# Transformer layer with two attention branches, a 32-expert top-4 mixture, layer norms

A Trainium2 kernel in Tile, and a series of changes to it. Each change is traced through the code, then its result is given.

After attention, a first layer norm and a router, the kernel loops over 32 experts: `up_proj`, `swiglu` and `down` run per expert on PE, ACT and DVE, and `combine` adds each gated result into the four PSUM tiles `acc[t][k]`. Weights are fetched on the SP queue in the order of `items`; the first `SMALL` items use ten slot tiles of 16 KiB per partition, and later ones are taken in pairs into five `ww` tiles, pair `i // 2` going to `big[i // 2 % 5]`. `D_sb`, which carries a `down` result from PSUM to `combine`, has one buffer, while `GT` and `aT` have two. Experts with more than 64 tokens are finished by `overflow` at iteration `OVER`, and `last_combine` adds the last expert before the second layer norm reads `acc`. Tile derives all semaphores and lets a new tile take its bytes only after every access to the old one.

## The inputs

The reference program's inputs, by name, type and shape:

~~~text
x: float32 [1, 256, 1024]
w_in: float32 [1, 1024, 4360]
b_forget: float32 [1, 8]
sink: float32 [1, 2, 4]
w_proj_swa: float32 [1, 512, 1024]
w_proj_fox: float32 [1, 512, 1024]
w_out: float32 [1, 1024, 1024]
ln1_g: float32 [1, 1024]
ln1_b: float32 [1, 1024]
w_router: float32 [1, 1024, 32]
b_router: float32 [1, 32]
w_gate_up: float32 [1, 32, 1024, 2048]
b_gate_up: float32 [1, 32, 2048]
w_down: float32 [1, 32, 1024, 1024]
b_down: float32 [1, 32, 1024]
ln2_g: float32 [1, 1024]
ln2_b: float32 [1, 1024]
~~~

## The kernel

This version passes the check below. Parts that the changes do not touch are left out, as marked.

~~~python
import math
from contextlib import ExitStack
import numpy as np
import concourse.bass as bass
import concourse.tile as tile
from concourse import mybir
from concourse.bass import ds
F32 = mybir.dt.float32
F32R = mybir.dt.float32r
I32 = mybir.dt.int32
AF = mybir.ActivationFunctionType
OP = mybir.AluOpType
AX = mybir.AxisListType
ET = mybir.EngineType
PSUM = bass.MemoryType.PSUM
P = 128
D = 1024
T = 256
NE = 32
CAP = 64
NEXTRA = T // CAP - 1
NSLOT = 16
OVER = 12
REST = 10
SMALL = 20
EPS = 1e-5
ALPHA = 2.0 ** 0.25
BIG = 1.0e30
QA, KA, VA, QF, KF, VF, FL, GA, GF, WIN = 0, 512, 640, 768, 1280, 1792, 2304, 2312, 3336, 4360
def layer(tc, x, w_in, b_forget, sink, w_proj_swa, w_proj_fox, w_out, ln1_g, ln1_b, w_router, b_router,
# ... lines 31 to 33 left out
    w_gate_up, w_down = w_gate_up[0], w_down[0]
    pe, act, dve, pool, sp = nc.tensor, nc.scalar, nc.vector, nc.gpsimd, nc.sync
    def row_bcast(ap, n):
        return bass.AP(tensor=ap.tensor, offset=ap.offset, ap=[[0, P], [1, n]])
    with ExitStack() as ctx:
        per = ctx.enter_context(tc.tile_pool(name="per", bufs=1))
        slot_of = [4, 5, 1, 0, 7, 8, 2, 3, 9, 6]
        small = ExitStack()
        slots = {i: small.enter_context(tc.tile_pool(name=f"slot{i}", bufs=1, side="right")) for i in reversed(slot_of)}
        ctx.enter_context(tc.manual_schedule())
        def slot_tile(i, dt=F32):
            return slots[i].tile([P, 4096], dt, name="w", tag="w")
        h_perm = per.tile([P, 2, 8, P], F32, name="h_perm")
        ident = per.tile([P, P], F32, name="ident")
        bT = per.tile([P, 8, 2, NE], F32, name="bT")
        iota_s = per.tile([P, CAP], F32, name="iota_s")
        posm = per.tile([P, 2, NE], F32, name="posm")
        gate = per.tile([P, 2, NE], F32, name="gate")
        novf = per.tile([1, 1], I32, name="novf")
        oexp = per.tile([1, NSLOT], I32, name="oexp")
        ooff = per.tile([P, NSLOT], F32, name="ooff")
        cnt = per.tile([P, NE], F32, name="cnt")
        ones = per.tile([P, P], F32, name="ones")
        eps = per.tile([P, 1], F32, name="eps")
        gcol = per.tile([P, 2, 8], F32, name="gcol")
        warm = per.tile([P, 1], F32, name="warm")
        tri = per.tile([P, P], F32, name="tri")
        alpha_i = per.tile([P, P], F32, name="alpha_i")
        gb = per.tile([P, 2, D], F32, name="gb")
        top = per.tile([P, 2, 8], F32, name="top")
        mask = per.tile([P, 2, NE], F32, name="mask")
        sel = per.tile([P, 2, 4, NE], F32, name="sel")
        def carve(tl, state, shape):
            n = int(np.prod(shape))
            v = tl[:, state[0]:state[0] + n]
            state[0] += n
            assert state[0] <= 4096
            names = "abcd"[:len(shape)]
            if len(shape) > 1:
                v = v.rearrange("p (" + " ".join(names) + ") -> p " + " ".join(names),
                                **{k: s for k, s in zip(names, shape)})
            return v
        flip = [0]
        def evac(dst, src, scale=None):
            flip[0] ^= 1
            if flip[0]:
                act.activation(dst, src, AF.Copy, scale=1.0 if scale is None else scale)
            elif scale is None:
                dve.tensor_copy(dst, src)
            else:
                dve.tensor_scalar(dst, src, scale, None, op0=OP.mult)
        def table(func):
            act.activation(warm, eps, func)
        def split(hi, lo, src):
            act.activation(hi, src, AF.Copy)
            dve.tensor_tensor(lo, src, hi.bitcast(F32), op=OP.subtract)
        items = [("G", 0, q) for q in range(4)]
        for e in range(1, NE):
            items += [("G", e, q) for q in range(4)] + [("D", e - 1, q) for q in range(2)]
        items += [("D", NE - 1, q) for q in range(2)]
        where, nxt, big = {}, [0], []
        def fetch(kind, e, q, r, n=1, steps=1):
            src, m = (w_gate_up, 2) if kind == "G" else (w_down, 4)
            src = src[e].rearrange("a (p c) n -> p (a c) n", c=8)[:, m * q:m * q + m * n, :]
            dst, k = r.rearrange("p (c n) -> p c n", c=m * n), m * n // steps
            for i in range(0, m * n, k):
                sp.dma_start(dst[:, i:i + k], src[:, i:i + k])
        def fetch_last(r):
            src, dst = w_down[NE - 1].rearrange("(p c) n -> p c n", c=8), r.rearrange("p (c n) -> p c n", c=8)
            for c0 in (0, 2, 4):
                sp.dma_start(dst[:, c0:c0 + 2], src[:, c0:c0 + 2])
            for k, c0, c1 in ((0, 6, 8), (1, 6, 7), (1, 7, 8)):
                ks = slice(512 * k, 512 * k + 512)
                sp.dma_start(dst[:, c0:c1, ks], src[:, c0:c1, ks])
        def big_tile():
            return big[nxt[0] // 2 % 5].tile([P, 2 * 4096], F32, name="ww", tag="ww")
        def load_next(n=1):
            while n > 0 and nxt[0] < len(items):
                i = nxt[0]
                kind, e, q = items[i]
                if i < SMALL:
                    where[kind, e, q] = slot_tile(slot_of[i % 10])
                    fetch(kind, slice(e, e + 1), q, where[kind, e, q])
                    m = 1
                else:
                    if not big:
                        small.close()
                        for u in reversed(range(5)):
                            big.append(ctx.enter_context(tc.tile_pool(name=f"two{u}", bufs=1, side="right")))
                        big.reverse()
                    r = big_tile()
                    where[kind, e] = r
                    for a in range(2):
                        where[kind, e, q + a] = r[:, 4096 * a:4096 * a + 4096]
                    if i + 2 < len(items):
                        fetch(kind, slice(e, e + 1), q, r, 2, 4 if i + 8 >= len(items) else 1)
                    else:
                        fetch_last(r)
                    m = 2
                nxt[0] += m
                n -= m
# ... lines 135 to 149 left out
        with tc.tile_pool(name="hd", bufs=1) as hd:
            x_sb = hd.tile([P, 2, D], F32, name="x_sb")
            for t in range(2):
                sp.dma_start(x_sb[:, t], x[t * P:(t + 1) * P])
            wr = hd.tile([P, 8, NE], F32, name="wr")
            brt = hd.tile([P, NE], F32, name="brt")
            lnr = hd.tile([16, P], F32, name="lnr")
            SUBS = [[(KA, 128)], [(VA, 128), (FL, 8)], [(QA, 128), (QA + 256, 128)], [(QA + 128, 128), (QA + 384, 128)]]
# ... lines 158 to 160 left out
            def load_in(i):
                r = waits[i % 3 if i < 12 else i % 2]
                n = sum(m for _, m in SUBS[i])
                raws[i] = []
                o = 0
                for n0, m in SUBS[i]:
                    dst = r[:, 8 * o:8 * (o + m)].rearrange("p (c n) -> p c n", n=m)
                    sp.dma_start(dst, w_in_v[:, :, n0:n0 + m])
                    raws[i].append(dst)
                    o += m
            p2_ctx = ExitStack()
            with ExitStack() as at_ctx:
                at_pool = ExitStack()
                at = at_pool.enter_context(tc.tile_pool(name="at", bufs=1))
                pjp = at_ctx.enter_context(tc.tile_pool(name="pj", bufs=2, space=PSUM))
                scp = at_ctx.enter_context(tc.tile_pool(name="sc", bufs=3, space=PSUM))
                tpp = at_ctx.enter_context(tc.tile_pool(name="tp", bufs=3, space=PSUM))
# ... lines 178 to 187 left out
                bfb = at.tile([P, 8], F32, name="bfb")
                sp.dma_start(bfb, row_bcast(b_forget, 8))
                snk = at.tile([P, 8], F32, name="snk")
                sp.dma_start(snk, row_bcast(sink, 8))
                dve.tensor_scalar(tri, jp, 0.0, None, op0=OP.is_ge)
                neg1 = at.tile([P, P], F32R, name="neg1")
                act.activation(neg1, ones, AF.Copy, scale=-1.0)
                odd = at.tile([P, 2], F32, name="odd")
                bgu = s8[:2 * NE, 0:1024]
                for k in range(2):
                    sp.dma_start(bgu[NE * k:NE * k + NE], b_gate_up[0][:, 1024 * k:1024 * k + 1024])
                v = at.tile([P, 2, 640], F32, name="v")
                cau = at.tile([P, 2, P], F32, name="cau")
                swa = at.tile([P, 3, P], F32, name="swa")
# ... lines 202 to 211 left out
                LF = at.tile([P, 2, 2, P], F32, name="S", bufs=2)
                pool.memset(LF, 0.0)
                x_v = x_sb.rearrange("p t (i c) -> p t c i", c=8)
                def turn_x(t, c0):
                    pt = (tpp if t else pjp).tile([P, 4, P], F32, name="tp" if t else "pj")
                    for c in range(4):
                        pe.transpose(pt[:, c, :], x_v[:, t, c0 + c, :], ident)
                    cs = slice(c0, c0 + 4)
                    split(xh[:, cs, t * P:(t + 1) * P], xl[:, cs, t * P:(t + 1) * P], pt)
                hls = {}
                def split_in(i, parts=(0, 1)):
                    if i >= len(SUBS):
                        return
                    n = sum(m for _, m in SUBS[i])
                    if i not in hls:
                        tl = slot_tile(1 + i % 3, F32R)
                        hls[i] = [tl[:, 8 * n * k:8 * n * (k + 1)].rearrange("p (c n) -> p c n", n=n) for k in (0, 1)]
                    for q in parts:
                        cs = slice(4 * q, 4 * q + 4)
                        for k, r in enumerate(raws[i]):
                            m = r.shape[2]
                            if i in (2, 3):
                                split(*[a[:, cs].rearrange("p c (g k e) -> p c g k e", k=2, e=64)[:, :, :, k, :]
                                        for a in hls[i]], r[:, cs].rearrange("p c (g e) -> p c g e", e=64))
                            else:
                                split(*[a[:, cs, 128 * k:128 * k + m] for a in hls[i]], r[:, cs])
                    if 1 in parts and i != 11:
                        nx = i + 3 if i < 11 else i + 2
                        if nx < len(SUBS):
                            load_in(nx)
                def projT(i, dst, scale=None):
                    hi, lo = hls[i]
                    n = hi.shape[2] // P
                    pt = pjp.tile([P, 2, T], F32, name="pj")
                    for j in range(n):
                        cs = slice(j * P, (j + 1) * P)
                        for c in range(8):
                            pe.matmul(pt[:, j, :], hi[:, c, cs], xh[:, c, :], start=c == 0, stop=False)
                            pe.matmul(pt[:, j, :], hi[:, c, cs], xl[:, c, :], start=False, stop=False)
                            pe.matmul(pt[:, j, :], lo[:, c, cs], xh[:, c, :], start=False, stop=c == 7)
                    evac(dst, pt if n > 1 else pt[:, 0], scale)
                def projN(i, dst):
                    hi, lo = hls[i]
                    n = hi.shape[2]
                    pt = pjp.tile([P, 2, 256], F32, name="pj")
                    for t in range(2):
                        ts = slice(t * P, (t + 1) * P)
                        for c in range(8):
                            pe.matmul(pt[:, t, :n], xh[:, c, ts], hi[:, c, :], start=c == 0 and t == 0, stop=False)
                            pe.matmul(pt[:, t, :n], xh[:, c, ts], lo[:, c, :], start=False, stop=False)
                            pe.matmul(pt[:, t, :n], xl[:, c, ts], hi[:, c, :], start=False, stop=c == 7 and t == 1)
                    for d, c0, c1 in dst:
                        evac(d, pt[:, :, c0:c1])
                fl = at.tile([P, 2, 8], F32, name="fl")
# ... lines 266 to 276 left out
                lf = at.tile([P, 2, 8], F32, name="lf")
                z, az, e1, u1, ln_u, d1, m1 = [at.tile([P, 2, 8], F32, name=f"lf{i}") for i in range(7)]
# ... lines 279 to 294 left out
                cum = at.tile([P, 2, 384], F32R, name="cum")
                cq = at.tile([P, 2, 8], F32, name="cq")
                def cums():
                    pt = tpp.tile([P, 2, T], F32, name="tp")
                    for hh in range(2):
                        for b in range(2):
                            pe.matmul(pt[:, hh, b * P:b * P + P], LF[:, b, hh, :], tri, start=not hh and not b, stop=False)
                        pe.matmul(pt[:, hh, P:], LF[:, 0, hh, :], ones, start=False, stop=hh > 0)
                    hi = at.tile([P, 2, T], F32R, name="S", bufs=2)
                    act.activation(hi, pt, AF.Copy)
                    even = hi.bitcast(F32)
                    lo = at.tile([P, 2, T], F32, name="PT")
# ... lines 307 to 311 left out
                    pq = tpp.tile([P, 2, 8], F32, name="tp")
# ... lines 313 to 320 left out
                nsnk = at.tile([P, 8], F32, name="nsnk")
                dve.tensor_scalar(nsnk, snk, -1.0, None, op0=OP.mult)
                st, PTs = {}, {}
                PTb.append(at.tile([P, 2, 384], F32, name="PT"))
                def scores(i):
# ... lines 326 to 328 left out
                    sc = [scp.tile([P, 384], F32, name="sc") for _ in range(2)]
# ... lines 330 to 339 left out
                    S = at.tile([P, 2, 384], F32, name="S", bufs=2)
                    mx = at.tile([P, 2, 2], F32, name="mx", bufs=2)
                    sm = at.tile([P, 2, 2], F32, name="sm", bufs=2)
# ... lines 343 to 362 left out
                    if not fox:
                        es = at.tile([P, 2, 2], F32, name="es", bufs=2)
# ... lines 365 to 373 left out
                def transposes(i):
                    S, PT = st[i], PTb[i % 2]
                    for s in range(2):
                        pt = tpp.tile([P, 384], F32, name="tp")
                        for b in range(3):
                            pe.transpose(pt[:, b * P:(b + 1) * P], S[:, s, b * P:(b + 1) * P], ident)
                        act.activation(PT[:, s], pt, AF.Copy)
                    PTs[i] = PT
                def pv(i):
                    fox, j = divmod(i, 4)
                    PT = PTs[i]
                    yt = tpp.tile([P, T], F32, name="tp")
                    for b, (o0, o1, c0) in enumerate(((0, 256, 0), (128, 256, 256))):
                        for s in range(2):
                            vc = 128 + 64 * (2 * j + s) if fox else 64 * s
                            pe.matmul(yt[64 * s:64 * s + 64, o0:o1], v[:, b, vc:vc + 64],
                                      PT[:, s, c0:c0 + o1 - o0], start=b == 0, stop=b == 1)
                    split(yh[:, fox, j], yl[:, fox, j], yt)
                hl, more2 = {}, []
                def split_u(u):
# ... lines 394 to 403 left out
                    else:
                        w_r = p2.tile([P, 2, 512], F32R, name="w_r", bufs=5)
# ... lines 406 to 409 left out
                for i in range(10):
# ... lines 411 to 422 left out
                    if i == 0:
                        pt = tpp.tile([P, 8, 2 * NE], F32, name="tp")
# ... lines 425 to 447 left out
                    if i == 8:
                        at_pool.close()
                        p2 = p2_ctx.enter_context(tc.tile_pool(name="p2", bufs=1))
# ... lines 451 to 458 left out
            xp = ctx.enter_context(tc.tile_pool(name="xp", bufs=2, space=PSUM))
            gp = ctx.enter_context(tc.tile_pool(name="gp", bufs=2, space=PSUM))
            accp = ctx.enter_context(tc.tile_pool(name="acc", bufs=1, space=PSUM))
            def acc_tiles():
                return [[accp.tile([P, 512], F32, name=f"acc{t}{k}") for k in range(2)] for t in range(2)]
            wb = hd.tile([P, 8, NE], F32, name="wb")
            gnat = hd.tile([P, 2, 8], F32, name="gnat")
            sums = hd.tile([P, 2, NE], F32, name="sums")
            lower = acc_tiles()
            banks = {(0, n0): lower[n0 // 2][n0 % 2] for n0 in range(4)}
            for i in range(2):
                banks[1, i] = gp.tile([P, 512], F32, name="G")
                banks[1, 2 + i] = xp.tile([P, 512], F32, name="X")
            def mix_lo(n0):
                ns = slice(2 * n0, 2 * n0 + 2)
                dve.tensor_tensor(xl[:, ns], raw_f[:, ns], xh[:, ns].bitcast(F32), op=OP.subtract)
# ... lines 475 to 501 left out
            mv = hd.tile([P, 2, 2], F32, name="mv")
            stt = [hd.tile([P, 2, 6], F32, name=f"stt{t}") for t in range(2)]
            rs = hd.tile([P, 2], F32, name="rs")
            nm = hd.tile([P, 2], F32, name="nm")
            OH0 = hd.tile([P, 2, 2, CAP], F32, name="OH0")
            tix = hd.tile([P, 2, 8], mybir.dt.uint32, name="tix")
            iota_e = hd.tile([P, NE], F32, name="iota_e")
            lgN = hd.tile([P, 2, NE], F32, name="lgN")
            shf = hd.tile([P, 2, NE], F32, name="shf")
            pool.iota(iota_e, pattern=[[1, NE]], base=0, channel_multiplier=0, allow_small_or_imprecise_dtypes=True)
            def out_proj(c, t, k):
                ts = slice(t * P, (t + 1) * P)
                hi, lo = hl[16 + 2 * c + k]
                for a, w in ((xh, hi), (xh, lo), (xl, hi)):
                    pe.matmul(po[t][k], a[:, c, ts], w, start=c == 0 and a is xh and w is hi, stop=c == 7 and a is xl)
            def residual(t, k):
                ks = slice(512 * k, 512 * k + 512)
                dve.scalar_tensor_tensor(r[:, t, ks], r[:, t, ks], ALPHA, po[t][k], op0=OP.mult, op1=OP.add)
                dve.bn_stats(stt[t][:, k], r[:, t, ks])
                if k:
                    dve.bn_aggr(mv[:, t], stt[t])
                    act.activation(rs[:, t:t + 1], mv[:, t, 1:2], AF.Sqrt, bias=eps)
            def shift(t):
                dve.reciprocal(rs[:, t:t + 1], rs[:, t:t + 1])
                dve.scalar_tensor_tensor(nm[:, t:t + 1], mv[:, t, 0:1], -1.0, rs[:, t:t + 1], op0=OP.mult, op1=OP.mult)
                dve.scalar_tensor_tensor(shf[:, t], sums[:, 0], nm[:, t:t + 1], sums[:, 1], op0=OP.mult, op1=OP.add)
            def normed(t):
                for k in range(2):
                    act.activation(h_perm[:, t].rearrange("p c i -> p i c")[:, 64 * k:64 * k + 64],
                                   r[:, t, 512 * k:512 * k + 512].rearrange("p (i c) -> p i c", c=8),
                                   AF.Identity, bias=nm[:, t:t + 1], scale=rs[:, t:t + 1])
            hT = {}
            def turn(t, k, eng):
                pt = gp.tile([P, 4, P], F32, name="G")
                for c in range(4):
                    pe.transpose(pt[:, c, :], r[:, t, (4 * k + c) * P:(4 * k + c + 1) * P], ident)
                hT[t, k] = p2.tile([P, 4, P], F32, name="hT", bufs=2)
                if eng is act:
                    act.activation(hT[t, k], pt, AF.Copy)
                else:
                    dve.tensor_copy(hT[t, k], pt)
            lg = {}
            def logits(t, k):
                if k == 0:
                    lg[t] = accp.tile([P, NE], F32, name="acc00")
                for c in range(4):
                    pe.matmul(lg[t], hT[t, k][:, c, :], wr[:, 4 * k + c, :], start=k + c == 0, stop=k == 1 and c == 3)
            def choice(t):
                dve.scalar_tensor_tensor(lgN[:, t], lg[t], rs[:, t:t + 1], shf[:, t], op0=OP.mult, op1=OP.add)
                dve.max(top[:, t], lgN[:, t])
                dve.max_index(tix[:, t], top[:, t], lgN[:, t])
                shp = [P, 4, NE]
                dve.tensor_tensor(sel[:, t], iota_e[:, None, :].to_broadcast(shp),
                                  tix[:, t, :4, None].to_broadcast(shp), op=OP.is_equal)
                dve.tensor_reduce(mask[:, t], sel[:, t].rearrange("p k e -> p e k"), axis=AX.X, op=OP.add)
            def positions(t):
                pt = accp.tile([P, NE], F32, name="acc01")
                if t:
                    pe.matmul(pt, ones, mask[:, 0], start=True, stop=False)
                pe.matmul(pt, tri, mask[:, t], start=not t, stop=True)
                dve.tensor_mul(posm[:, t], pt, mask[:, t])
                dve.tensor_tensor(OH0[:, t], iota_s[:, None, :].to_broadcast([P, 2, CAP]),
                                  posm[:, t, 0:2, None].to_broadcast([P, 2, CAP]), op=OP.is_equal)
            def gather0(t, h):
                for c in range(4):
                    pe.matmul(pg[h][:, c, :], h_perm[:, t, 4 * h + c, :], OH0[:, t].rearrange("p a s -> p (a s)"),
                              start=t == 0 and c == 0, stop=t == 1 and c == 3)
            for c in range(4):
                for k in range(2):
# ... lines 571 to 573 left out
                if c == 0:
                    pt = gp.tile([P, 16], F32, name="G")
# ... lines 576 to 581 left out
                if c == 2:
                    pt = gp.tile([P, 2 * NE], F32, name="G")
# ... lines 584 to 611 left out
            pg = [xp.tile([P, 4, 2 * CAP], F32, name="X") for _ in range(2)]
# ... lines 613 to 624 left out
            gather0(1, 1)
            acc = acc_tiles()
            p2_ctx.close()
        with tc.tile_pool(name="mo", bufs=1) as mo:
            b_dn = mo.tile([NE, D], F32, name="rows")
            act.dma_start(b_dn, b_down[0])
            mo.tile([P, 8, P], F32, name="G_sb")
            for _ in range(2):
                mo.tile([P, 4, 2, CAP], F32, name="tb", bufs=2)
            xTs, GTs, aTs, Ds = {}, {}, {}, {}
            NB = NEXTRA * NE
            lst = mo.tile([P, 2, NSLOT], F32, name="lst")
            def overflow_list():
                w = mo.tile([P, 5, NB], F32, name="aT", bufs=2)
                incl, ovf, hit, num = w[:, 0], w[:, 1], w[:, 2], w[:, 3:5]
                nth = mo.tile([P, 1], F32, name="nth")
                found = mo.tile([P, 2], F32, name="found")
# ... lines 642 to 656 left out
            def overflow_offsets():
                pt = xp.tile([P, 2, NSLOT], F32, name="X")
                pe.matmul(pt, ones, lst, start=True, stop=True)
                dve.tensor_copy(oexp, pt[0:1, 0])
                act.activation(ooff, pt[:, 1], AF.Copy)
            def onehot(g):
                OH = mo.tile([P, 2, 2, CAP], F32, name="OH")
                shp = [P, 2, 2, CAP]
                dve.tensor_tensor(OH, iota_s[:, None, None, :].to_broadcast(shp),
                                  posm[:, :, 2 * g:2 * g + 2, None].to_broadcast(shp), op=OP.is_equal)
                return OH
            def gather(g, OH, c0):
                if c0 == 0:
                    xTs[g] = mo.tile([P, 8, 2, CAP], F32, name="xTe", bufs=2)
                pt = xp.tile([P, 4, 2 * CAP], F32, name="X")
                for c in range(4):
                    for t in range(2):
                        pe.matmul(pt[:, c, :], h_perm[:, t, c0 + c, :], OH[:, t].rearrange("p a s -> p (a s)"),
                                  start=t == 0, stop=t == 1)
                dve.tensor_copy(xTs[g][:, c0:c0 + 4].rearrange("p c a s -> p c (a s)"), pt)
            def weighted(pos, gcol):
                OHg = mo.tile([P, 2, 2, CAP], F32, name="OHg")
                for t in range(2):
                    dve.tensor_scalar(OHg[:, t], iota_s[:, None, :].to_broadcast([P, 2, CAP]), pos[:, t],
                                      gcol[:, t], op0=OP.is_equal, op1=OP.mult)
                return OHg
            def scatter(OHg):
                GT = mo.tile([P, T], F32, name="GT", bufs=2)
                pt = xp.tile([P, T], F32, name="X")
                for t in range(2):
                    pe.transpose(pt[:, t * P:(t + 1) * P], OHg[:, t].rearrange("p k s -> p (k s)"), ident)
                act.activation(GT, pt, AF.Copy)
                return GT
            def up_proj(xT_e, weights):
                G = [gp.tile([P, 512], F32, name="G") for _ in range(2)]
                for c in range(8):
                    if c % 2 == 0:
                        w = weights("G", c // 2).rearrange("p (c n) -> p c n", c=2)
                    for hf in range(2):
                        for k in range(2):
                            n0 = k * 1024 + hf * 512
                            pe.matmul(G[hf][64 * k:64 * k + 64, :], xT_e[:, c, :], w[:, c % 2, n0:n0 + 512],
                                      start=c == 0, stop=c == 7)
                G_sb = mo.tile([P, 8, P], F32, name="G_sb")
                for hf in range(2):
                    dst = G_sb.rearrange("q c p -> q p c")[:, 64 * hf:64 * hf + 64]
                    src = G[hf].rearrange("q (p c) -> q p c", c=8)
                    if hf:
                        dve.tensor_copy(dst, src)
                    else:
                        act.activation(dst, src, AF.Copy)
                return G_sb
            def swiglu(G_sb, bias):
                aT = mo.tile([P, 8, CAP], F32, name="aT", bufs=2)
                for c0 in (0, 4):
                    pt = xp.tile([P, 4, 2, CAP], F32, name="X")
                    for c in range(4):
                        pe.transpose(pt[:, c].rearrange("p k s -> p (k s)"), G_sb[:, c0 + c, :], ident)
                    tb = mo.tile([P, 4, 2, CAP], F32, name="tb", bufs=2)
                    sg = mo.tile([P, 4, CAP], F32, name="sg", bufs=2)
                    dve.tensor_tensor(tb, pt, bias[:, c0:c0 + 4, :, None].to_broadcast([P, 4, 2, CAP]), op=OP.add)
                    dve.tensor_scalar(tb, tb, 7.0, None, op0=OP.min)
                    act.activation(sg, tb[:, :, 0, :], AF.Sigmoid, scale=1.702)
                    dve.tensor_scalar(tb[:, :, 1, :], tb[:, :, 1, :], -7.0, 1.0, op0=OP.max, op1=OP.add)
                    dve.tensor_mul(tb[:, :, 1, :], tb[:, :, 1, :], tb[:, :, 0, :])
                    dve.tensor_mul(aT[:, c0:c0 + 4], tb[:, :, 1, :], sg)
                return aT
            def down(aT, weights):
                pt = xp.tile([P, 512], F32, name="X")
                for c in range(8):
                    if c % 4 == 0:
                        w = weights("D", c // 4).rearrange("p (c n) -> p c n", c=4)
                    for k in range(2):
                        pe.matmul(pt[64 * k:64 * k + 64, :], aT[:, c, :], w[:, c % 4, k * 512:(k + 1) * 512],
                                  start=c == 0, stop=c == 7)
                return pt
            def halves(pt):
                D_sb = mo.tile([P, 512], F32, name="D_sb")
                act.activation(D_sb[:, :256], pt[:, :256], AF.Copy)
                dve.tensor_copy(D_sb[:, 256:], pt[:, 256:])
                return D_sb
            def combine(GT, D_sb, first=False):
                for t in range(2):
                    for k in range(2):
                        r = slice(64 * k, 64 * k + 64)
                        pe.matmul(acc[t][k], GT[r, t * P:(t + 1) * P], D_sb[r, :], start=first, stop=False)
            def overflow():
                w2 = big_tile()
                ws = [w2[:, 4096 * i:4096 * i + 4096] for i in range(2)]
                with tc.For_i(0, n_ov, 1) as i:
                    e = nc.values_load(oexp[0:1, ds(i, 1)], engines=(ET.SP, ET.DVE), min_val=0, max_val=NE - 1)
                    def weights(kind, q):
                        fetch(kind, ds(e, 1), q, ws[q % 2])
                        return ws[q % 2]
                    pos = mo.tile([P, 2, 1], F32, name="opos")
                    gcol = mo.tile([P, 2, 1], F32, name="ogate")
                    bcol = mo.tile([P, 8, 2], F32, name="obias")
                    dve.tensor_tensor(pos, posm[:, :, ds(e, 1)], ooff[:, None, ds(i, 1)].to_broadcast([P, 2, 1]),
                                      op=OP.subtract)
                    dve.tensor_copy(gcol, gate[:, :, ds(e, 1)])
                    dve.tensor_copy(bcol[:, :, :, None], bT[:, :, :, ds(e, 1)])
                    OH = mo.tile([P, 2, CAP], F32, name="sg", bufs=2)
                    xT_e = mo.tile([P, 8, P], F32, name="G_sb")[:, :, :CAP]
                    for t in range(2):
                        dve.tensor_scalar(OH[:, t], iota_s, pos[:, t], None, op0=OP.is_equal)
                    pt = xp.tile([P, 8, CAP], F32, name="X")
                    for c in range(8):
                        for t in range(2):
                            pe.matmul(pt[:, c, :], h_perm[:, t, c, :], OH[:, t], start=t == 0, stop=t == 1)
                    dve.tensor_copy(xT_e, pt)
                    aT = swiglu(up_proj(xT_e, weights), bcol)
                    GT = scatter(weighted(pos, gcol))
                    combine(GT, halves(down(aT, weights)))
            def ln2_rows(rows):
                for a in range(2):
                    for k in range(2):
                        cs = slice(512 * k, 512 * k + 512)
                        pt = xp.tile([P, 512], F32, name="X")
                        pe.matmul(pt, ones[NE * a:NE * a + 1, :], rows[NE * a:NE * a + 1, cs], start=True, stop=True)
                        act.activation(gb[:, a, cs], pt, AF.Copy)
            xTs[0] = mo.tile([P, 8, 2, CAP], F32, name="xTe", bufs=2)
            for c in range(8):
                dst, src = xTs[0][:, c].rearrange("p a s -> p (a s)"), pg[c // 4][:, c % 4]
                if c < 4:
                    dve.tensor_scalar(dst, src, gcol[:, 0, c:c + 1], gcol[:, 1, c:c + 1], op0=OP.mult, op1=OP.add)
                else:
                    act.activation(dst, src, AF.Identity, scale=gcol[:, 0, c:c + 1], bias=gcol[:, 1, c:c + 1])
            gx = mo.tile([P, 2, 4], F32, name="gx")
            gs = mo.tile([P, 2], F32, name="gs")
# ... lines 786 to 794 left out
            for a, op in ((0, OP.mult), (1, OP.add)):
                for t in range(2):
                    dve.tensor_tensor(h_perm[:, t], h_perm[:, t], gb[:, a].rearrange("p (i c) -> p c i", c=8), op=op)
            last = NE - 1
            hv = h_perm.rearrange("p t c i -> p t i c")
            for e in range(NE):
                g = e // 2
                OHg = weighted(posm[:, :, e:e + 1], gate[:, :, e:e + 1])
                if e % 2 == 0 and e + 2 <= last:
                    OH = onehot(g + 1)
                G_sb = up_proj(xTs[g][:, :, e % 2, :], lambda kind, q: where[kind, e, q])
                load_next({2: 0, 3: 10, OVER: 2}.get(e, 4))
                if e > 1 and e != OVER + 1:
                    combine(GTs[e - 2], Ds[e - 2], e == 2)
                if e == REST + 1:
                    ln2_rows(rows)
                if e == REST:
                    pt = xp.tile([P, T], F32, name="X")
                    for t in range(2):
                        pe.transpose(pt[:NE, t * P:(t + 1) * P], gate[:, t], ident)
                    gateT = mo.tile([NE, T], F32, name="sg", bufs=2)
                    act.activation(gateT, pt[:NE], AF.Copy)
                    for t in range(2):
                        for k in range(2):
                            pe.matmul(acc[t][k], alpha_i, hv[:, t, 64 * k:64 * k + 64, :], start=False, stop=False)
                    for t in range(2):
                        for k in range(2):
                            pe.matmul(acc[t][k], gateT[:, t * P:(t + 1) * P], b_dn[:, k * 512:(k + 1) * 512],
                                      start=False, stop=False)
                    rows = mo.tile([NE + 1, D], F32, name="rows")
                    act.dma_start(rows[0:1], ln2_g)
                    act.dma_start(rows[NE:], ln2_b)
                GTs[e] = scatter(OHg)
                if 2 * (g + 1) <= last:
                    gather(g + 1, OH, 4 * (e % 2))
                aTs[e] = swiglu(G_sb, bT[:, :, :, e])
                if e == last:
                    table(AF.Sqrt)
                if e:
                    pt = down(aTs[e - 1], lambda kind, q: where[kind, e - 1, q])
                    load_next(0 if e == 2 else 2)
                    Ds[e - 1] = halves(pt)
                if e == 0:
                    pt = xp.tile([P, NE], F32, name="X")
                    for t in range(2):
                        pe.matmul(pt, ones, mask[:, t], start=t == 0, stop=t == 1)
                    act.activation(cnt, pt, AF.Copy)
                    overflow_list()
                if e == OVER:
                    overflow_offsets()
                    combine(GTs[e - 1], Ds[e - 1])
                    n_ov = nc.values_load(novf, min_val=0, max_val=NSLOT - 1)
                    with tc.If(n_ov > 0):
# ... lines 848 to 850 left out
            mv = mo.tile([P, 2, 2], F32, name="mv2")
            rs = mo.tile([P, 2], F32, name="rs2")
            nm = mo.tile([P, 1], F32, name="nm2")
            stt = mo.tile([P, 2, 2, 6], F32, name="stt2")
            cs = [slice(512 * k, 512 * k + 512) for k in range(2)]
            def stats(t, k):
                dve.bn_stats(stt[:, t, k], acc[t][k])
                if k == 1:
                    dve.bn_aggr(mv[:, t], stt[:, t])
                    act.activation(rs[:, t:t + 1], mv[:, t, 1:2], AF.Sqrt, bias=eps)
            wv = where["D", last].rearrange("p (c n) -> p c n", c=8)
            pt = [xp.tile([P, 256], F32, name="X") for _ in range(2)]
            def last_down(k, c0, c1):
                for c in range(c0, c1):
                    for j in range(2):
                        n0 = 512 * k + 256 * j
                        pe.matmul(pt[k][64 * j:64 * j + 64], aTs[last][:, c, :], wv[:, c, n0:n0 + 256],
                                  start=c == 0, stop=c == 7)
            def last_combine(k):
                D2 = mo.tile([P, 512], F32, name="tb", bufs=2)
                for r in (slice(0, 64), slice(64, P)):
                    act.activation(D2[r, :256], pt[k][:64], AF.Copy)
                    dve.tensor_copy(D2[r, 256:], pt[k][64:])
                for t in range(2):
                    r = slice(64 * t, 64 * t + 64)
                    pe.matmul(acc[t][k], GTs[last][r, t * P:(t + 1) * P], D2[r], start=False, stop=True)
                for t in range(2):
                    stats(t, k)
            for c in (0, 2, 4):
                for k in range(2):
                    last_down(k, c, c + 2)
                if c == 0:
                    combine(GTs[last - 1], Ds[last - 1])
            last_down(0, 6, 8)
            last_down(1, 6, 7)
            last_combine(0)
            last_down(1, 7, 8)
            last_combine(1)
            def scaled(t, k):
                dve.scalar_tensor_tensor(y[:, t, cs[k]], acc[t][k], mv[:, t, 0:1], gb[:, 0, cs[k]],
                                         op0=OP.subtract, op1=OP.mult)
            def shifted(t, k):
                dve.scalar_tensor_tensor(y[:, t, cs[k]], y[:, t, cs[k]], rs[:, t:t + 1], gb[:, 1, cs[k]],
                                         op0=OP.mult, op1=OP.add)
                sp.dma_start(out[t * P:(t + 1) * P, cs[k]], y[:, t, cs[k]])
            dve.reciprocal(rs[:, 0:1], rs[:, 0:1])
            dve.scalar_tensor_tensor(nm, mv[:, 0, 0:1], -1.0, rs[:, 0:1], op0=OP.mult, op1=OP.mult)
            act.activation(y[:, 0, cs[1]], acc[0][1], AF.Identity, bias=nm, scale=rs[:, 0:1])
            for a, op in ((0, OP.mult), (1, OP.add)):
                pool.tensor_tensor(y[:, 0, cs[1]], y[:, 0, cs[1]], gb[:, a, cs[1]], op=op)
# ... lines 901 to 907 left out
_INS = ['x', 'w_in', 'b_forget', 'sink', 'w_proj_swa', 'w_proj_fox', 'w_out', 'ln1_g', 'ln1_b', 'w_router', 'b_router',
        'w_gate_up', 'b_gate_up', 'w_down', 'b_down', 'ln2_g', 'ln2_b']
_OUTS = [((1, T, D), 'float32')]
def kernel(**inputs):
# ... lines 912 to 915 left out
    from concourse.bass_utils import run_bass_kernel_spmd as _run
    nc = _bacc.Bacc("TRN2", target_bir_lowering=False, num_devices=1, dynamic_dma_scratch_size=1024)
    arrays, args = {}, []
    for name in _INS:
        a = _np.ascontiguousarray(inputs[name])
        arrays[f"in_{name}_dram"] = a
        args.append(nc.dram_tensor(f"in_{name}_dram", a.shape, _mybir.dt.from_np(a.dtype), kind="ExternalInput").ap())
    for i, (shape, dtype) in enumerate(_OUTS):
        dt = _mybir.dt.from_np(_np.dtype(dtype))
        args.append(nc.dram_tensor(f"out_{i}_dram", shape, dt, kind="ExternalOutput").ap())
    with _tile.TileContext(nc) as tc:
        layer(tc, *args)
    r = _run(nc, [arrays], core_ids=[0])
    return r.results[0]["out_0_dram"]
~~~

## The check

Each version is built for the chip and then run in the instruction-level simulator with its race detector on. The run must end, and the outputs must be finite and agree with the reference within bounds. A version can fail by a data race (a PSUM bank conflict among them), a semaphore race, a deadlock, NaN or inf, wrong values, a read of memory that it has not written, or a refusal by the build. The simulator fills memory that was never written with NaN and refuses most reads of bytes that still belong to an earlier tile. Tile gives a tile its slot at its first write; tiles of one tag take their slots in the order in which the code first writes them, while other ready work may be reordered; a deadlock over slots is found when the kernel is built.

## Change 1, to the kernel above

~~~diff
--- before.py
+++ after.py
@@ -88,16 +88,14 @@
             act.activation(hi, src, AF.Copy)
             dve.tensor_tensor(lo, src, hi.bitcast(F32), op=OP.subtract)
         items = [("G", 0, q) for q in range(4)]
-        for e in range(1, NE):
+        for e in range(1, NE - 1):
             items += [("G", e, q) for q in range(4)] + [("D", e - 1, q) for q in range(2)]
-        items += [("D", NE - 1, q) for q in range(2)]
+        items += [("D", NE - 2, q) for q in range(2)] + [(k, NE - 1, q) for k, n in (("G", 4), ("D", 2)) for q in range(n)]
         where, nxt, big = {}, [0], []
-        def fetch(kind, e, q, r, n=1, steps=1):
+        def fetch(kind, e, q, r, n=1):
             src, m = (w_gate_up, 2) if kind == "G" else (w_down, 4)
             src = src[e].rearrange("a (p c) n -> p (a c) n", c=8)[:, m * q:m * q + m * n, :]
-            dst, k = r.rearrange("p (c n) -> p c n", c=m * n), m * n // steps
-            for i in range(0, m * n, k):
-                sp.dma_start(dst[:, i:i + k], src[:, i:i + k])
+            sp.dma_start(r.rearrange("p (c n) -> p c n", c=m * n), src)
         def fetch_last(r):
             src, dst = w_down[NE - 1].rearrange("(p c) n -> p c n", c=8), r.rearrange("p (c n) -> p c n", c=8)
             for c0 in (0, 2, 4):
@@ -126,7 +124,7 @@
                     for a in range(2):
                         where[kind, e, q + a] = r[:, 4096 * a:4096 * a + 4096]
                     if i + 2 < len(items):
-                        fetch(kind, slice(e, e + 1), q, r, 2, 4 if i + 8 >= len(items) else 1)
+                        fetch(kind, slice(e, e + 1), q, r, 2)
                     else:
                         fetch_last(r)
                     m = 2
@@ -804,7 +802,7 @@
                     OH = onehot(g + 1)
                 G_sb = up_proj(xTs[g][:, :, e % 2, :], lambda kind, q: where[kind, e, q])
                 load_next({2: 0, 3: 10, OVER: 2}.get(e, 4))
-                if e > 1 and e != OVER + 1:
+                if 1 < e < last and e != OVER + 1:
                     combine(GTs[e - 2], Ds[e - 2], e == 2)
                 if e == REST + 1:
                     ln2_rows(rows)
@@ -830,10 +828,14 @@
                 aTs[e] = swiglu(G_sb, bT[:, :, :, e])
                 if e == last:
                     table(AF.Sqrt)
-                if e:
+                if 0 < e < last:
                     pt = down(aTs[e - 1], lambda kind, q: where[kind, e - 1, q])
                     load_next(0 if e == 2 else 2)
                     Ds[e - 1] = halves(pt)
+                if e == last - 1:
+                    pt = down(aTs[e], lambda kind, q: where[kind, e, q])
+                    combine(GTs[e - 1], Ds[e - 1])
+                    combine(GTs[e], halves(pt))
                 if e == 0:
                     pt = xp.tile([P, NE], F32, name="X")
                     for t in range(2):
@@ -867,7 +869,7 @@
                         pe.matmul(pt[k][64 * j:64 * j + 64], aTs[last][:, c, :], wv[:, c, n0:n0 + 256],
                                   start=c == 0, stop=c == 7)
             def last_combine(k):
-                D2 = mo.tile([P, 512], F32, name="tb", bufs=2)
+                D2 = mo.tile([P, 512], F32, name="D2", bufs=2)
                 for r in (slice(0, 64), slice(64, P)):
                     act.activation(D2[r, :256], pt[k][:64], AF.Copy)
                     dve.tensor_copy(D2[r, 256:], pt[k][64:])
@@ -879,8 +881,6 @@
             for c in (0, 2, 4):
                 for k in range(2):
                     last_down(k, c, c + 2)
-                if c == 0:
-                    combine(GTs[last - 1], Ds[last - 1])
             last_down(0, 6, 8)
             last_down(1, 6, 7)
             last_combine(0)
~~~

The change queues expert `NE - 2`'s down weights before expert `NE - 1`'s `G` weights, makes each `fetch` call a single DMA, finishes expert `NE - 2` inside iteration `last - 1`, and gives `D2` its own tag. Two things are to be checked: whether every `ww` tile is filled before its reads and refilled only after them, and whether each expert reaches `acc` exactly once before `D_sb` is rewritten.

`items` ends with `D` 29 at index 182, `D` 30 at 184, `G` 31 at 186 and 188, and `D` 31 at 190. Each pair goes to `big[i // 2 % 5]`, here tiles 1, 2, 3, 4, 0, last held by `G` 29, `G` 29, `D` 28, `G` 30, `G` 30. Iteration 3 reads items 16 to 19 after three iterations that queue ten, so at least ten, one per slot tile, are queued at loop entry. With ten, `load_next` brings `nxt` to 32 after iteration 3, to at least 186 on entering iteration 30 and to 192 inside it. `D` 30 is queued before its `down`, and `G` 31 before iteration `last`. A refill waits for the old tile's release, and the old readers stand earlier in the code.

The top `combine` serves experts 0 to 28 except 11, which `e == OVER` adds. In iteration 30, `combine(GTs[e - 1], Ds[e - 1])` adds 29 before `halves(pt)` is evaluated for 30, so the one `D_sb` slot is read before it is rewritten. Expert 31 goes through `D2`.

Verdict: it passes the check.

Result: the version passed the check.

## Change 2, on top of change 1

~~~diff
--- before.py
+++ after.py
@@ -735,9 +735,12 @@
                 return D_sb
             def combine(GT, D_sb, first=False):
                 for t in range(2):
-                    for k in range(2):
+                    for k, h in ((0, 0), (1, 1), (0, 1), (1, 0)):
                         r = slice(64 * k, 64 * k + 64)
-                        pe.matmul(acc[t][k], GT[r, t * P:(t + 1) * P], D_sb[r, :], start=first, stop=False)
+                        pe.matmul(acc[t][h][:, 256 * k:256 * k + 256], GT[r, t * P:(t + 1) * P],
+                                  D_sb[r, 256 * h:256 * h + 256], start=first and k == h, stop=False)
+            def quarters(ap, h):
+                return ap.rearrange("p (k h n) -> p k h n", k=2, h=2)[:, :, h]
             def overflow():
                 w2 = big_tile()
                 ws = [w2[:, 4096 * i:4096 * i + 4096] for i in range(2)]
~~~

The change makes `combine` issue four 256-column matmuls per `t`, sending row group `k`, column half `h` of `D_sb` to `acc[t][h]` at column `256 * k`, and defines `quarters`. Two things are to be checked: whether every other writer and reader of `acc` uses that same column order, and whether `start=first and k == h` clears each `acc` bank once, ahead of its other matmuls.

In `down`, row group `k` of the result holds output columns from `512 * k`. The new `combine` sends row group 0, half 1, columns 256 to 511, to `acc[t][1]` at column 0. The `REST` matmuls, `last_combine` and `scaled` take that place as column 512. The orders disagree and the sums would be wrong, but those uses begin at iteration 10, while the first `combine` runs at `e == 2`.

At `e == 2` the pairs (0, 0) and (1, 1) carry `start` and are the first into their banks; the other two have `start=False` and find the bits clear. The flags hold.

What breaks is that both row groups now write into each `acc` bank. (1, 1) contracts rows 64 to 127 into `acc[t][1]`, and (0, 1) follows at once with rows 0 to 63 into the same bank, on all 128 partitions. Both read the half of `D_sb` that one DVE copy wrote, so no wait falls between them. The Trainium skill (PSUM — Partial Sum Buffer) says different row tiles may not access one bank at the same time and that software must order them. Here nothing does, and the two writes collide.

Verdict: it fails with a data race.

Result: the version failed with a data race.

~~~text
PsumBankConflict: PSUM bank conflict (core 0): PE WRITE(acc01_2200) and the earlier PE WRITE(acc01_2200) both use PSUM bank 5, partitions 0-31, and nothing orders them: the earlier instruction is PE instruction #1486 and engine PE is only synchronized with PE instructions through #1452. PSUM collision: two Tensor Engine matmuls from different row tiles (stationary operands at SBUF partitions 64 and 0, tiling mode 64x128) write the same PSUM bank quadrant (partitions 0-127 and 0-127) without ordering. The PE array runs different row tiles of one tiling mode concurrently; on trn2 this is NRT error 1004 (PSUM_COLLISION) at 4 or more fp32 columns per matmul and silently wrong sums at 1-2 columns. Order the two with a semaphore wait, or put them on different banks. (neuron-cc's scheduler fences such pairs, in a pass concourse does not run; Tile serializes the accesses to each PSUM bank.)
[cut]
~~~

## Change 3, to the kernel above

~~~diff
--- before.py
+++ after.py
@@ -20,9 +20,10 @@
 CAP = 64
 NEXTRA = T // CAP - 1
 NSLOT = 16
-OVER = 12
-REST = 10
-SMALL = 20
+NORM = 8
+REST = 14
+OVER = 20
+SMALL = 32
 EPS = 1e-5
 ALPHA = 2.0 ** 0.25
 BIG = 1.0e30
@@ -39,7 +40,7 @@
         per = ctx.enter_context(tc.tile_pool(name="per", bufs=1))
         slot_of = [4, 5, 1, 0, 7, 8, 2, 3, 9, 6]
         small = ExitStack()
-        slots = {i: small.enter_context(tc.tile_pool(name=f"slot{i}", bufs=1, side="right")) for i in reversed(slot_of)}
+        slots = {i: small.enter_context(tc.tile_pool(name=f"slot{i}", bufs=1, side="right")) for i in reversed(slot_of[1:] + slot_of[:1])}
         ctx.enter_context(tc.manual_schedule())
         def slot_tile(i, dt=F32):
             return slots[i].tile([P, 4096], dt, name="w", tag="w")
~~~

The change raises `REST`, `OVER` and `SMALL`, adds `NORM`, and rotates the order in which the `slot` pools are opened. Two things are to be checked: whether each `two{u}` pool, when first written after `small.close()`, covers only slots whose weights have had their last read, and whether `big_tile()` in `overflow` at the new `OVER` takes a `ww` tile holding no weights still to be read.

Each `two{u}` spans two slots, and both sets are opened from the right: `two1` covers slots 0 and 7, `two2` 8 and 2, `two3` 3 and 9, `two4` 6 and 4, `two0` 5 and 1. With ten items queued at loop entry, one per slot tile, iteration 3 leaves `nxt` at 32, with items 22 to 31 in slots 1, 0, 7, 8, 2, 3, 9, 6, 4, 5. Item 32 goes to `two1`, over items 23 and 24 of `G` 4, already read. Item 34 goes to `two2`, over item 26, a `D` 3 weight that iteration 4's `down` still reads; item 36 goes to `two3`, over item 28 of `G` 5. Tile releases a tile after all its accessors, so these fetches wait for those reads. Items 26 to 31 stand ahead of them on SP, so no circle forms. Items 38 and 40, for `two4` and `two0`, are queued after `up_proj` of iteration 5 has read items 29 to 31.

Iteration 20 enters with `nxt` at 32 + 16 * 6 = 128 and adds 2 and 2, giving 132. `big_tile()` then takes `big[66 % 5]`, tile 1, last filled with items 122 and 123. These are `D` 19, which the `down` of iteration 20 has read above the `If`.

Verdict: it passes the check.

Result: the version passed the check.

## Change 4, on top of change 1

~~~diff
--- before.py
+++ after.py
@@ -802,7 +802,7 @@
                     OH = onehot(g + 1)
                 G_sb = up_proj(xTs[g][:, :, e % 2, :], lambda kind, q: where[kind, e, q])
                 load_next({2: 0, 3: 10, OVER: 2}.get(e, 4))
-                if 1 < e < last and e != OVER + 1:
+                if e > 1 and e != OVER + 1:
                     combine(GTs[e - 2], Ds[e - 2], e == 2)
                 if e == REST + 1:
                     ln2_rows(rows)
@@ -828,14 +828,10 @@
                 aTs[e] = swiglu(G_sb, bT[:, :, :, e])
                 if e == last:
                     table(AF.Sqrt)
-                if 0 < e < last:
+                if e:
                     pt = down(aTs[e - 1], lambda kind, q: where[kind, e - 1, q])
                     load_next(0 if e == 2 else 2)
                     Ds[e - 1] = halves(pt)
-                if e == last - 1:
-                    pt = down(aTs[e], lambda kind, q: where[kind, e, q])
-                    combine(GTs[e - 1], Ds[e - 1])
-                    combine(GTs[e], halves(pt))
                 if e == 0:
                     pt = xp.tile([P, NE], F32, name="X")
                     for t in range(2):
@@ -869,7 +865,7 @@
                         pe.matmul(pt[k][64 * j:64 * j + 64], aTs[last][:, c, :], wv[:, c, n0:n0 + 256],
                                   start=c == 0, stop=c == 7)
             def last_combine(k):
-                D2 = mo.tile([P, 512], F32, name="D2", bufs=2)
+                D2 = mo.tile([P, 512], F32, name="tb", bufs=2)
                 for r in (slice(0, 64), slice(64, P)):
                     act.activation(D2[r, :256], pt[k][:64], AF.Copy)
                     dve.tensor_copy(D2[r, 256:], pt[k][64:])
@@ -881,6 +877,8 @@
             for c in (0, 2, 4):
                 for k in range(2):
                     last_down(k, c, c + 2)
+                if c == 0:
+                    combine(GTs[last - 1], Ds[last - 1])
             last_down(0, 6, 8)
             last_down(1, 6, 7)
             last_combine(0)
~~~

The change moves the `combine` calls for experts `last - 2` and `last - 1` and the `down` call for `last - 1` back to their original places and returns `D2` to tag `tb`, keeping the reordered `items` and single-DMA fetches. Two things are to be checked: whether `where["D", last - 1]` keeps its `ww` tile until `down` reads it in iteration `last`, and whether each expert reaches `acc` once before `D_sb` is rewritten.

`D` 30 is items 184 and 185, pair 92, so it lives in `big[92 % 5]`, tile 2. The list has 192 items and its last pair, 95, goes to tile 0; the next pair for tile 2 would be 97, which does not exist. `G` 31 takes tiles 3 and 4. `overflow` borrows its tile at iteration 12, long before. `where["D", last - 1]` therefore stays in place until `down(aTs[e - 1], ...)` reads it in iteration 31. All 192 items are queued by the end of iteration 30: `nxt` is 32 entering iteration 4, and 26 iterations of six and one of four follow.

Iteration 30 writes `Ds[29]`, and the `combine` at the top of iteration 31 reads it before that iteration's `halves` writes `Ds[30]`. After the loop, `combine(GTs[last - 1], Ds[last - 1])` runs once, after the `c == 0` round. `GT` has two buffers, for experts 30 and 31 by then, since 29 was read before `scatter`. `D2` in tag `tb` is 512 floats, as a `tb` tile is. Every expert reaches `acc` once.

Verdict: it passes the check.

Result: the version passed the check.

## Change 5, on top of change 1

~~~diff
--- before.py
+++ after.py
@@ -832,10 +832,6 @@
                     pt = down(aTs[e - 1], lambda kind, q: where[kind, e - 1, q])
                     load_next(0 if e == 2 else 2)
                     Ds[e - 1] = halves(pt)
-                if e == last - 1:
-                    pt = down(aTs[e], lambda kind, q: where[kind, e, q])
-                    combine(GTs[e - 1], Ds[e - 1])
-                    combine(GTs[e], halves(pt))
                 if e == 0:
                     pt = xp.tile([P, NE], F32, name="X")
                     for t in range(2):
~~~

The change deletes the block at `e == last - 1` that ran `down` on `aTs[e]` and called `combine` for `Ds[e - 1]` and for the new result. Two things are to be checked: whether `Ds[last - 2]` reaches `acc` through a `combine` call, and whether `aTs[last - 1]` passes through `down` and is added to `acc` before `stats` reads it.

In iteration 30 `Ds[e - 1] = halves(pt)` writes `Ds[29]`, which is `Ds[last - 2]`. The `combine` at the top of the loop runs under `1 < e < last`, so its final call is at `e = 30` and adds `Ds[28]`. The call for `Ds[29]` stood in the block that the diff deletes. After the loop only `last_combine` writes `acc`, from `GTs[last]` and `D2`. Nothing adds expert 29.

`aTs[30]`, which is `aTs[last - 1]`, is written by `swiglu` in iteration 30. The `down` in the loop takes `aTs[e - 1]` under `0 < e < last`, so it stops at `aTs[29]`, and `last_down` reads `aTs[last]`, number 31. The deleted block held the one `down` of `aTs[30]`, so expert 30 never becomes a `D_sb` tile and is not added either.

Every instruction left still has its inputs, so the kernel builds, ends and stays finite. `stats` then reads `acc` without what `down` gives for the first 64 tokens of two of the 32 experts, and tokens routed to them receive wrong sums.

Verdict: it gives wrong values.

Result: the version gave wrong values.

~~~text
output 0 (1, 256, 1024): relative error 3.170e-02 (under 2e-2 is asked for); farthest at (0, 171, 324): 3.649923801422119 for -0.36454424262046814
~~~

## Change 6, on top of change 1

~~~diff
--- before.py
+++ after.py
@@ -88,9 +88,9 @@
             act.activation(hi, src, AF.Copy)
             dve.tensor_tensor(lo, src, hi.bitcast(F32), op=OP.subtract)
         items = [("G", 0, q) for q in range(4)]
-        for e in range(1, NE - 1):
+        for e in range(1, NE):
             items += [("G", e, q) for q in range(4)] + [("D", e - 1, q) for q in range(2)]
-        items += [("D", NE - 2, q) for q in range(2)] + [(k, NE - 1, q) for k, n in (("G", 4), ("D", 2)) for q in range(n)]
+        items += [("D", NE - 1, q) for q in range(2)]
         where, nxt, big = {}, [0], []
         def fetch(kind, e, q, r, n=1):
             src, m = (w_gate_up, 2) if kind == "G" else (w_down, 4)
~~~

The change restores the original `items` order, so expert `NE - 1`'s `G` weights are queued before expert `NE - 2`'s `D` weights, while `down` for that expert stays in iteration `last - 1`. Two things are to be checked: whether `load_next` has set and fetched `where["D", last - 1]` by that `down`, and whether each `ww` tile refilled by then has had its last read.

With this order `G` 31 is items 184 to 187, `D` 30 items 188 and 189, and `D` 31 items 190 and 191. Iteration 3 ends with `nxt` at 32; iterations 4 to 29 add six each, except `OVER`, which adds four by the printed calls, so `nxt` is at least 186 on entering iteration 30. `load_next(4)` after `up_proj` raises it to at least 190, which queues items 188 and 189 and sets `where["D", 30]`. The block at `e == last - 1` calls its `down` further on, so the name exists and PE waits for the fetch.

`D` 30 is pair 94 and goes to `big[4]`, last held by pair 89, `G` 30's first half. `D` 31 goes to `big[0]`, last held by `G` 30's second half. `up_proj` of iteration 30 stands before both fetches. `G` 31 takes tiles 2 and 3, from the second half of `G` 29 and from `D` 28, both read in iteration 29. Each refill waits only for earlier reads, so SP never waits on the new `down`.

Verdict: it passes the check.

Result: the version passed the check.
